# A change to a kernel

A Trainium2 kernel in Tile. Each change is traced through the code before it is run; then its result is given, and at the end why.

## The inputs

From the reference program:

~~~python
D_MODEL = 4096
BATCH = 1
SEQ = 256
DEPTH = 1
CHUNK = 64
GMLP_BLOCK = 128
GMLP_WIDTH = D_MODEL // 2
GMLP_GROUP_DIM = 128
GMLP_GROUPS = GMLP_WIDTH // GMLP_GROUP_DIM
DN_WIDTH = D_MODEL // 2
DN_HEAD_DIM = 128
DN_HEADS = DN_WIDTH // DN_HEAD_DIM
CONV_WIDTH = 4
NORM_EPS = 1e-6
IN_SIZES = (GMLP_WIDTH, GMLP_WIDTH, GMLP_WIDTH, 3 * DN_WIDTH, DN_WIDTH, DN_HEADS, DN_HEADS, D_MODEL, D_MODEL)
N_IN_COLS = 3 * GMLP_WIDTH + 4 * DN_WIDTH + 2 * DN_HEADS + 2 * D_MODEL
kernel_name = "hybrid_gmlp_gated_deltanet_trunk"
_first_inputs = setup_inputs
_narrow_inputs = setup_inputs
~~~

The reference program's inputs, by name, type and shape:

~~~text
x: float32 [1, 256, 4096]
norm_g: float32 [1, 4096]
w_in: float32 [1, 4096, 22560]
conv_w: float32 [1, 4, 6144]
a_log: float32 [1, 16]
dt_bias: float32 [1, 16]
dn_norm_g: float32 [1, 128]
ln_g: float32 [1, 2048]
ln_b: float32 [1, 2048]
w_s: float32 [1, 16, 128, 128]
b_s: float32 [1, 16, 128]
w_br_gmlp: float32 [1, 2048, 4096]
w_br_dn: float32 [1, 2048, 4096]
w_out: float32 [1, 4096, 4096]
final_g: float32 [4096]
~~~

## The kernel

This version passes the check below.

~~~python
from contextlib import ExitStack
import numpy as np
import concourse.bass as bass
import concourse.tile as tile
from concourse import mybir
from concourse._compat import with_exitstack
F32 = mybir.dt.float32
F32R = mybir.dt.float32r
AF = mybir.ActivationFunctionType
ALU = mybir.AluOpType
AX = mybir.AxisListType
PSUM = bass.MemoryType.PSUM
DRAM = bass.MemoryType.DRAM
P = 128
S = 256
D = 4096
KT = D // P
W = D // 2
NC = 512
EPS = 1e-6
U0, V0, ZG0, Q0, K0, VV0, ZD0, BA0, GG0, GD0 = (
    0, 2048, 4096, 6144, 8192, 10240, 12288, 14336, 14368, 18464)
KPD = 2
LEAD = 2
BLK = 64
TAIL = 4
class Job:
    def __init__(self, w, col, nk, src, done, before=None):
        self.w, self.col, self.nk, self.src = w, col, nk, src
        self.done, self.before = done, before
@with_exitstack
def trunk(ctx, tc, t):
    nc = tc.nc
    V, A, T, G = nc.vector, nc.scalar, nc.tensor, nc.gpsimd
    cst = ctx.enter_context(tc.tile_pool(name="cst", bufs=1))
    xtp = ctx.enter_context(tc.tile_pool(name="xtp", bufs=1))
    wp = ctx.enter_context(tc.tile_pool(name="wp", bufs=3))
    dr = ctx.enter_context(tc.tile_pool(name="dr", bufs=1, space=DRAM))
    pm = ctx.enter_context(tc.tile_pool(name="pm", bufs=6, space=PSUM))
    ps = ctx.enter_context(tc.tile_pool(name="ps", bufs=2, space=PSUM))
    def bank():
        return ps.tile([P, 512], F32, name="side")
    ng = cst.tile([P, KT], F32, name="ng")
    xs = [xtp.tile([P, 2, 4, S], F32R, name=f"xs{k}") for k in range(KT // 4)]
    ident = cst.tile([P, P], F32, name="ident")
    upr = cst.tile([P, P], F32, name="upr")
    low = cst.tile([P, P], F32, name="low")
    lowr = cst.tile([P, P], F32R, name="lowr")
    ones = cst.tile([P, P], F32, name="ones")
    half = cst.tile([P, 8], F32, name="half")
    rstd = cst.tile([P, 2], F32, name="rstd")
    dng = cst.tile([P, P], F32, name="dng")
    alog = cst.tile([P, 16], F32, name="alog")
    dtb = cst.tile([P, 16], F32, name="dtb")
    beta = cst.tile([P, 2, 16], F32, name="beta")
    gl = cst.tile([P, 2, 16], F32, name="gl")
    glh = cst.tile([P, 2, 16], F32R, name="glh")
    gll = cst.tile([P, 2, 16], F32R, name="gll")
    gam = cst.tile([P, 16], F32, name="gam")
    kdec = cst.tile([P, 16], F32, name="kdec")
    ygs = [dr.tile([P, 4, S], F32, name=f"ygs{c}") for c in range(4)]
    yds = [dr.tile([P, 4, S], F32, name=f"yds{c}") for c in range(4)]
    pres = {(q, g): dr.tile([S + 3, NC], F32, name=f"pre{q}{g}") for q in "kqv" for g in range(4)}
    sgs = [dr.tile([P, 2, NC], F32, name=f"sgs{c}") for c in range(16)]
    V.memset(ones, 1.0)
    V.memset(half, -0.5)
    def rs(out, in_, n):
        G.tensor_tensor(out=out, in0=in_, in1=half[:, 0:n], op=ALU.pow)
    lanes = [[], []]
    wait = [0, 0]
    def step():
        for i, q in enumerate(lanes):
            if wait[i] > 0:
                wait[i] -= 1
                continue
            while q:
                try:
                    n = next(q[0])
                    wait[i] = (n or 1) - 1
                    break
                except StopIteration:
                    q.pop(0)
    def drain(only=None):
        while any(q for i, q in enumerate(lanes) if only is None or i in only):
            step()
    def done_by(what):
        if lanes[0] or lanes[1]:
            print("unfinished before", what, [[g.__name__ for g in q] for q in lanes])
        drain()
    def heads(b):
        return b.rearrange("p (h e) -> p h e", h=4)
    pend = []
    def fetch(job, k, apart=False):
        raw = wp.tile([P, KPD, NC], F32, name="raw", bufs=5)
        src = job.w[k * P:(k + KPD) * P, job.col:job.col + NC].rearrange("(k p) c -> p k c", p=P)
        if apart:
            for kk in range(KPD):
                nc.sync.dma_start(out=raw[:, kk], in_=src[:, kk])
        else:
            nc.sync.dma_start(out=raw, in_=src)
        return raw
    def split0(raw):
        h = wp.tile([P, KPD, NC], F32R, name="wh")
        l = wp.tile([P, KPD, NC], F32R, name="wl")
        r = xraw.pop(0)
        for kk in range(KPD):
            A.copy(h[:, kk], raw[:, kk])
            V.tensor_tensor(out=l[:, kk], in0=raw[:, kk], in1=h[:, kk].bitcast(F32), op=ALU.subtract)
            split_xk(r, kk, kk)
        return h, l
    def split(raw, end=False):
        pool, tag = (pd, "e") if end else (wp, "")
        h = pool.tile([P, KPD, NC], F32R, name="wh" + tag, bufs=TAIL if end else 3)
        l = pool.tile([P, KPD, NC], F32R, name="wl" + tag, bufs=TAIL if end else 3)
        A.copy(h, raw)
        V.tensor_tensor(out=l, in0=raw, in1=h.bitcast(F32), op=ALU.subtract)
        return h, l
    def mms(job, k, h, l, acc, ms=(0, 1)):
        for kk in range(KPD):
            a, r = job.src(k + kk)
            f, e = k + kk == 0, k + kk == job.nk - 1
            for m in ms:
                xh = a[:, 0, r, m * P:(m + 1) * P]
                xl = a[:, 1, r, m * P:(m + 1) * P]
                T.matmul(acc[m], lhsT=xh, rhs=h[:, kk], start=f, stop=False)
                T.matmul(acc[m], lhsT=xh, rhs=l[:, kk], start=False, stop=False)
                T.matmul(acc[m], lhsT=xl, rhs=h[:, kk], start=False, stop=e)
    def stream():
        units = [(j, k) for j in jobs for k in range(0, j.nk, KPD)]
        raws, sp, acc, late = {}, {}, None, []
        for i in range(len(units) + LEAD):
            if i < len(units):
                j, k = units[i]
                if k == 0 and j.before:
                    j.before()
            if i == 0:
                for n in range(4):
                    raws[n] = fetch(*units[n], n == 0)
                    first_x(n)
            elif i + 3 < len(units):
                first_x(i + 3)
                raws[i + 3] = fetch(*units[i + 3])
            if i < len(units):
                if i == 0:
                    sp[i] = split0(raws.pop(i))
                else:
                    split_x(i)
                    sp[i] = split(raws.pop(i), i >= len(units) - TAIL)
            n = i - LEAD
            if n >= 0:
                j, k = units[n]
                if k == 0:
                    acc = [pm.tile([P, 512], F32, name="acc") for _ in range(2)]
                u = sp.pop(n)
                if n < len(units) - TAIL:
                    mms(j, k, *u, acc)
                    if k + KPD == j.nk:
                        j.done(acc)
                    step()
                else:
                    drain()
                    mms(j, k, *u, acc, (0,))
                    late.append((k, u))
        j.done(acc, 0)
        for k, u in late:
            mms(j, k, *u, acc, (1,))
        j.done(acc, 1)
    phb = ExitStack()
    pb = phb.enter_context(tc.tile_pool(name="pb", bufs=1))
    xraw = {}
    def first_x(i):
        if i < KT // KPD:
            xraw[i] = pb.tile([P, KPD, S], F32, name="xraw", bufs=4)
            src = t["xT"][i * KPD * P:(i + 1) * KPD * P, :].rearrange("(k p) s -> p k s", p=P)
            if i == 0:
                nc.scalar.dma_start(out=xraw[i][:, 0], in_=src[:, 0])
                nc.scalar.dma_start(out=ng, in_=t["norm_g"])
                nc.scalar.dma_start(out=xraw[i][:, 1], in_=src[:, 1])
            else:
                (nc.scalar if i < 4 else nc.sync).dma_start(out=xraw[i], in_=src)
    def split_x(i):
        if i < KT // KPD:
            r = xraw.pop(i)
            for kk in range(KPD):
                split_xk(r, kk, i * KPD + kk)
    def split_xk(r, kk, k):
        g = ng[:, k:k + 1]
        h, l = xs[k // 4][:, 0, k % 4], xs[k // 4][:, 1, k % 4]
        A.activation(h, r[:, kk], AF.Copy, scale=g)
        V.scalar_tensor_tensor(out=l, in0=r[:, kk], scalar=g, in1=h.bitcast(F32),
                               op0=ALU.mult, op1=ALU.subtract)
    lng = pb.tile([P, W], F32, name="lng")
    lnb = pb.tile([P, W], F32, name="lnb")
    wst = pb.tile([P, 16, P], F32, name="wst")
    bs = pb.tile([P, 16], F32, name="bs")
    vg = [pb.tile([P, W], F32, name=f"vg{m}") for m in range(2)]
    vsum = pb.tile([P, 8], F32, name="vsum")
    st = pb.tile([P, 16], F32, name="st")
    def norm_gen():
        yield 10
        G.dma_start(out=ident, in_=t["ident"])
        G.dma_start(out=upr, in_=t["upr"])
        G.dma_start(out=low, in_=t["low"])
        G.dma_start(out=dng, in_=t["dn_norm_g"].partition_broadcast(P))
        G.dma_start(out=alog, in_=t["a_log"].partition_broadcast(P))
        G.dma_start(out=dtb, in_=t["dt_bias"].partition_broadcast(P))
        yield 4
        V.tensor_copy(lowr, low)
        zz = pb.tile([3, NC], F32, name="zz")
        G.memset(zz, 0.0)
        yield 2
        for p in pres.values():
            G.dma_start(out=p[0:3], in_=zz)
        for m in range(2):
            for c in range(8):
                xt = pb.tile([P, NC], F32, name="xt", bufs=3)
                nc.sync.dma_start(out=xt, in_=t["x"][m * P:(m + 1) * P, c * NC:(c + 1) * NC])
                yield
                A.activation(xt, xt, AF.Square, accum_out=st[:, m * 8 + c:m * 8 + c + 1])
        yield
        ss = cst.tile([P, 2], F32, name="ss")
        V.tensor_reduce(out=ss, in_=st.rearrange("p (m c) -> p m c", m=2), axis=AX.X, op=ALU.add)
        V.tensor_scalar(out=ss, in0=ss, scalar1=1.0 / D, scalar2=EPS, op0=ALU.mult, op1=ALU.add)
        rs(rstd, ss, 2)
        yield
        G.dma_start(out=lng, in_=t["ln_g"].partition_broadcast(P))
        G.dma_start(out=lnb, in_=t["ln_b"].partition_broadcast(P))
        G.dma_start(out=wst, in_=t["w_sT"])
        G.dma_start(out=bs, in_=t["b_sT"])
        G.memset(wst[64:P, :, 0:64], 0.0)
        yield
    lanes[0].append(norm_gen())
    def done_v(c):
        def f(acc):
            def gen():
                for m in range(2):
                    A.activation(vg[m][:, c * NC:(c + 1) * NC], acc[m], AF.Gelu,
                                 scale=rstd[:, m:m + 1], accum_out=vsum[:, m * 4 + c:m * 4 + c + 1])
                yield
                if c == 3:
                    yield from ln_gen()
            lanes[0].append(gen())
        return f
    def ln_gen():
        mu = pb.tile([P, 2], F32, name="mu")
        s2 = pb.tile([P, 8], F32, name="s2")
        V.tensor_reduce(out=mu, in_=vsum.rearrange("p (m c) -> p m c", m=2), axis=AX.X, op=ALU.add)
        V.tensor_scalar(out=mu, in0=mu, scalar1=1.0 / W, scalar2=None, op0=ALU.mult)
        for m in range(2):
            for c in range(4):
                v = vg[m][:, c * NC:(c + 1) * NC]
                V.tensor_scalar(out=v, in0=v, scalar1=mu[:, m:m + 1], scalar2=None, op0=ALU.subtract)
                j = pb.tile([P, NC], F32, name="xt", bufs=3)
                A.activation(j, v, AF.Square, accum_out=s2[:, m * 4 + c:m * 4 + c + 1])
                yield
        r = pb.tile([P, 2], F32, name="r")
        V.tensor_reduce(out=r, in_=s2.rearrange("p (m c) -> p m c", m=2), axis=AX.X, op=ALU.add)
        V.tensor_scalar(out=r, in0=r, scalar1=1.0 / W, scalar2=EPS, op0=ALU.mult, op1=ALU.add)
        r2 = pb.tile([P, 2], F32, name="r2")
        rs(r2, r, 2)
        yield 2
        for c in range(4):
            for m in range(2):
                v = vg[m][:, c * NC:(c + 1) * NC]
                V.scalar_tensor_tensor(out=v, in0=v, scalar=r2[:, m:m + 1],
                                       in1=lng[:, c * NC:(c + 1) * NC], op0=ALU.mult, op1=ALU.mult)
                V.tensor_tensor(out=v, in0=v, in1=lnb[:, c * NC:(c + 1) * NC], op=ALU.add)
                yield
    gu = {}
    def done_u(c):
        def f(acc):
            u = pb.tile([P, 2, NC], F32, name="gu", bufs=2)
            gu[c] = u
            def gen():
                for m in range(2):
                    A.activation(u[:, m], acc[m], AF.Gelu, scale=rstd[:, m:m + 1])
                yield
            lanes[0].append(gen())
        return f
    def done_z(c):
        def f(acc):
            z = pb.tile([P, 2, NC], F32, name="zt", bufs=2)
            def gen():
                for m in range(2):
                    A.activation(z[:, m], acc[m], AF.Silu, scale=rstd[:, m:m + 1])
                yield
                u = gu.pop(c)
                for m in range(2):
                    V.tensor_tensor(out=z[:, m], in0=z[:, m], in1=u[:, m], op=ALU.mult)
                    b = bank()
                    for i in range(4):
                        g = c * 4 + i
                        T.matmul(b[:, i * P:(i + 1) * P], lhsT=wst[:, g], rhs=vg[m][:, g * P:(g + 1) * P],
                                 start=True, stop=True)
                    yield
                    for i in range(4):
                        g = c * 4 + i
                        o = z[:, m, i * P:(i + 1) * P]
                        V.scalar_tensor_tensor(out=o, in0=b[:, i * P:(i + 1) * P], scalar=bs[:, g:g + 1],
                                               in1=o, op0=ALU.add, op1=ALU.mult)
                    yield
                for m in range(2):
                    b = bank()
                    for i in range(4):
                        T.transpose(out=b[:, i * P:(i + 1) * P], in_=z[:, m, i * P:(i + 1) * P], identity=ident)
                    yield
                    y = pb.tile([P, 4, P], F32, name="yt", bufs=2)
                    A.copy(y, heads(b))
                    yield
                    nc.sync.dma_start(out=ygs[c][:, :, m * P:(m + 1) * P], in_=y)
            lanes[0].append(gen())
        return f
    def ba_gen():
        w = pb.tile([P, KT, 32], F32, name="baw")
        nc.sync.dma_start(out=w, in_=t["w_in"][:, BA0:BA0 + 32].rearrange("(k p) c -> p k c", p=P))
        yield 6
        hl = pb.tile([P, KT + 1, 2, 32], F32R, name="bahl")
        V.memset(hl[:, KT].bitcast(F32), 0.0)
        A.copy(hl[:, 0:KT, 0], w)
        yield
        V.tensor_tensor(out=hl[:, 0:KT, 1], in0=w, in1=hl[:, 0:KT, 0].bitcast(F32), op=ALU.subtract)
        yield 2
        b = bank()
        for k in range(KT):
            T.matmul(b, lhsT=hl[:, k:k + 2].rearrange("p k e c -> p (k e c)"), rhs=xs[k // 4][:, :, k % 4],
                     start=k == 0, stop=k == KT - 1)
            if k % 4 == 3:
                yield
        bt = pb.tile([BLK, 2, S], F32, name="bt")
        A.copy(bt, b[0:BLK].rearrange("p (e s) -> p e s", e=2))
        yield 2
        b = bank()
        for m in range(2):
            T.transpose(out=b[:, m * P:m * P + BLK], in_=bt[:, 0, m * P:(m + 1) * P], identity=ident[0:BLK, 0:BLK])
            T.transpose(out=b[:, m * P + BLK:(m + 1) * P], in_=bt[:, 1, m * P:(m + 1) * P],
                        identity=ident[0:BLK, 0:BLK])
        yield
        bv = b[:, 0:S].rearrange("p (m c) -> p m c", m=2)
        ba = pb.tile([P, 2, 32], F32, name="ba")
        A.copy(ba, bv[:, :, 32:64])
        V.tensor_tensor(out=ba, in0=ba, in1=bv[:, :, 64:96], op=ALU.add)
        V.tensor_tensor(out=ba, in0=ba, in1=bv[:, :, 0:32], op=ALU.add)
        z = pb.tile([P, 2, 16], F32, name="z")
        for m in range(2):
            A.activation(beta[:, m], ba[:, m, 0:16], AF.Sigmoid, scale=rstd[:, m:m + 1])
            V.scalar_tensor_tensor(out=z[:, m], in0=ba[:, m, 16:32], scalar=rstd[:, m:m + 1],
                                   in1=dtb, op0=ALU.mult, op1=ALU.add)
        yield
        zp = pb.tile([P, 2, 16], F32, name="zp")
        V.tensor_scalar(out=zp, in0=z, scalar1=0.0, scalar2=None, op0=ALU.max)
        u = pb.tile([P, 2, 16], F32, name="u")
        V.scalar_tensor_tensor(out=u, in0=zp, scalar=-2.0, in1=z, op0=ALU.mult, op1=ALU.add)
        A.activation(u, u, AF.Exp)
        ea = pb.tile([P, 16], F32, name="ea")
        A.activation(ea, alog, AF.Exp)
        yield
        q = pb.tile([P, 2, 16], F32, name="q")
        V.tensor_scalar(out=q, in0=u, scalar1=2.0, scalar2=None, op0=ALU.add)
        V.reciprocal(q, q)
        V.tensor_tensor(out=q, in0=q, in1=u, op=ALU.mult)
        q2 = pb.tile([P, 2, 16], F32, name="q2")
        V.tensor_tensor(out=q2, in0=q, in1=q, op=ALU.mult)
        p = pb.tile([P, 2, 16], F32, name="p")
        V.tensor_scalar(out=p, in0=q2, scalar1=1.0 / 19, scalar2=1.0 / 17, op0=ALU.mult, op1=ALU.add)
        for n in (15, 13, 11, 9, 7, 5, 3, 1):
            V.tensor_tensor(out=p, in0=p, in1=q2, op=ALU.mult)
            V.tensor_scalar(out=p, in0=p, scalar1=1.0 / n, scalar2=None, op0=ALU.add)
        V.tensor_tensor(out=p, in0=p, in1=q, op=ALU.mult)
        V.scalar_tensor_tensor(out=p, in0=p, scalar=2.0, in1=zp, op0=ALU.mult, op1=ALU.add)
        for m in range(2):
            V.scalar_tensor_tensor(out=gl[:, m], in0=p[:, m], scalar=-1.0, in1=ea, op0=ALU.mult, op1=ALU.mult)
        yield
        V.tensor_copy(glh, gl)
        V.tensor_tensor(out=gll, in0=gl, in1=glh.bitcast(F32), op=ALU.subtract)
        b = bank()
        T.matmul(b[:, 0:16], lhsT=upr, rhs=gl[:, 1], start=True, stop=True)
        T.matmul(b[:, 16:32], lhsT=low, rhs=gl[:, 0], start=True, stop=True)
        A.activation(gam, b[:, 0:16], AF.Exp)
        A.activation(kdec, b[:, 16:32], AF.Exp)
        yield
    pha = ExitStack()
    pa = None
    def open_a():
        nonlocal pa
        done_by("b")
        phb.close()
        pa = pha.enter_context(tc.tile_pool(name="pa", bufs=1))
    kTs, qTs, ktk, vtk, zgs = {}, {}, {}, {}, {}
    def tok4():
        return pa.tile([P, 2, NC], F32, name="tok4", bufs=4)
    def tmp2():
        return pa.tile([P, 4, P], F32, name="tmp2", bufs=4)
    def bc(a):
        return a.unsqueeze(2).broadcast_to([P, 4, P])
    def done_conv(kind, g):
        c0 = {"q": 0, "k": W, "v": 2 * W}[kind] + g * NC
        pre = pres[kind, g]
        def f(acc):
            def gen():
                x = (tok4() if kind == "q" else
                     pa.tile([P, 2, NC], F32, name=kind + "tok", bufs=2 if kind == "v" else 1))
                for m in range(2):
                    A.activation(x[:, m], acc[m], AF.Copy, scale=rstd[:, m:m + 1])
                yield
                nc.sync.dma_start(out=pre[3:].rearrange("(m p) c -> p m c", m=2), in_=x)
                yield
                for i in (3, 0, 1, 2):
                    cw = pa.tile([P, NC], F32, name="cw", bufs=2)
                    nc.sync.dma_start(out=cw, in_=t["conv_w"][i, c0:c0 + NC].partition_broadcast(P))
                    if i < 3:
                        h = tok4()
                        nc.sync.dma_start(out=h, in_=pre[i:i + S].rearrange("(m p) c -> p m c", m=2))
                    yield 2
                    for m in range(2):
                        if i == 3:
                            V.tensor_tensor(out=x[:, m], in0=x[:, m], in1=cw, op=ALU.mult)
                        else:
                            V.tensor_tensor(out=h[:, m], in0=h[:, m], in1=cw, op=ALU.mult)
                            V.tensor_tensor(out=x[:, m], in0=x[:, m], in1=h[:, m], op=ALU.add)
                yield
                A.activation(x, x, AF.Silu)
                if kind == "v":
                    vtk[g] = x
                    return
                ss = pa.tile([P, 2, 4], F32, name="ss" + kind)
                for m in range(2):
                    sq = tmp2()
                    A.activation(sq, heads(x[:, m]), AF.Square)
                    V.tensor_reduce(out=ss[:, m], in_=sq, axis=AX.X, op=ALU.add)
                yield
                sf = ss.rearrange("p m h -> p (m h)")
                V.tensor_scalar(out=sf, in0=sf, scalar1=EPS, scalar2=None, op0=ALU.add)
                r = pa.tile([P, 2, 4], F32, name="r" + kind)
                rf = r.rearrange("p m h -> p (m h)")
                rs(rf, sf, 8)
                if kind == "q":
                    G.tensor_scalar(out=rf, in0=rf, scalar1=float(P) ** -0.5, scalar2=None, op0=ALU.mult)
                yield 2
                xT = pa.tile([P, 4, S], F32, name=kind + "T")
                for m in range(2):
                    V.tensor_tensor(out=heads(x[:, m]), in0=heads(x[:, m]), in1=bc(r[:, m]), op=ALU.mult)
                    yield
                    b = bank()
                    for h in range(4):
                        T.transpose(out=b[:, h * P:(h + 1) * P], in_=x[:, m, h * P:(h + 1) * P], identity=ident)
                    yield
                    A.copy(xT[:, :, m * P:(m + 1) * P], heads(b))
                if kind == "k":
                    ktk[g], kTs[g] = x, xT
                else:
                    qTs[g] = xT
                    lanes[1].append(dn_gen(g))
                yield
            lanes[0].append(gen())
        return f
    def done_zd(g):
        def f(acc):
            z = pa.tile([P, 2, 4, P], F32, name="zg")
            zgs[g] = z
            def gen():
                for m in range(2):
                    A.activation(z[:, m], acc[m].rearrange("p (h e) -> p h e", h=4), AF.Silu,
                                 scale=rstd[:, m:m + 1])
                yield
                V.tensor_tensor(out=z.rearrange("p m h e -> p (m h) e"), in0=z.rearrange("p m h e -> p (m h) e"),
                                in1=dng.unsqueeze(1).broadcast_to([P, 8, P]), op=ALU.mult)
                yield
            lanes[0].append(gen())
        return f
    def dn_gen(g):
        kT, qT, kt, vt = kTs.pop(g), qTs.pop(g), ktk.pop(g), vtk.pop(g)
        h0 = g * 4
        bp = beta[:, :, h0:h0 + 4]
        nts, ats = [], []
        nscr = dr.tile([16, BLK, BLK], F32, name="nscr", bufs=2)
        for m in range(2):
            gh = pa.tile([P, 4, P], F32R, name="gh")
            gw = pa.tile([P, 4, P], F32R, name="gw")
            for dst, src in ((gh, glh), (gw, gll)):
                V.tensor_tensor(out=dst, in0=upr.unsqueeze(1).broadcast_to([P, 4, P]),
                                in1=bc(src.bitcast(F32)[:, m, h0:h0 + 4]), op=ALU.mult)
            yield 2
            b = bank()
            T.matmul(b, lhsT=lowr, rhs=gh.rearrange("p h e -> p (h e)"), start=True, stop=False)
            T.matmul(b, lhsT=lowr, rhs=gw.rearrange("p h e -> p (h e)"), start=False, stop=True)
            dt = tmp2()
            A.activation(dt, heads(b), AF.Exp)
            V.tensor_tensor(out=dt, in0=dt, in1=upr.unsqueeze(1).broadcast_to([P, 4, P]), op=ALU.mult)
            yield
            nt = pa.tile([P, 4, P], F32, name=f"nt{m}")
            at = pa.tile([P, 4, P], F32, name=f"at{m}")
            ms = slice(m * P, (m + 1) * P)
            for q in range(2):
                b = bank()
                for i in range(2):
                    h = q * 2 + i
                    T.matmul(b[:, i * S:i * S + P], lhsT=kT[:, h, ms], rhs=kT[:, h, ms], start=True, stop=True)
                    T.matmul(b[:, i * S + P:i * S + S], lhsT=kT[:, h, ms], rhs=qT[:, h, ms], start=True, stop=True)
                yield
                bv = b.rearrange("p (i c e) -> p i c e", i=2, c=2)
                for i in range(2):
                    h = q * 2 + i
                    V.scalar_tensor_tensor(out=nt[:, h], in0=bv[:, i, 0], scalar=bp[:, m, h:h + 1],
                                           in1=dt[:, h], op0=ALU.mult, op1=ALU.mult)
                V.tensor_tensor(out=at[:, q * 2:q * 2 + 2], in0=bv[:, :, 1], in1=dt[:, q * 2:q * 2 + 2], op=ALU.mult)
                yield
            nts.append(nt)
            ats.append(at)
        yield
        for m in range(2):
            for i in range(2):
                nc.sync.dma_start(
                    out=nscr.rearrange("(m i h) a b -> m i a h b", m=2, i=2)[m, i],
                    in_=nts[m][i * BLK:(i + 1) * BLK, :, i * BLK:(i + 1) * BLK])
        nl = pa.tile([P, BLK, BLK], F32, name="big")
        xs = pa.tile([P, 8, BLK], F32, name="xs")
        tm = pa.tile([P, 8, BLK], F32, name="tm")
        nc.sync.dma_start(out=xs, in_=t["delta"])
        yield 3
        for c in range(8):
            nc.sync.dma_start(out=nl[c * 16:(c + 1) * 16], in_=nscr)
            if c % 2:
                yield
        yield 4
        done = 0.0
        for j in range(BLK - 1):
            n = BLK - 1 - j
            tv = tm[:, :, 0:n]
            V.tensor_tensor(out=tv, in0=xs[:, :, j:j + 1].broadcast_to([P, 8, n]),
                            in1=nl[:, j, j + 1:].unsqueeze(1).broadcast_to([P, 8, n]), op=ALU.mult)
            V.tensor_tensor(out=xs[:, :, j + 1:], in0=xs[:, :, j + 1:], in1=tv, op=ALU.subtract)
            done += 2 * (8 * n / 0.96 + 70)
            if done > (700 if lanes[0] else 1100):
                done = 0.0
                yield
        xscr = dr.tile([16, BLK, BLK], F32, name="xscr", bufs=2)
        big = pa.tile([P, 8, 4, P], F32, name="big")
        xts, os, w, st_ = [big[:, 0], big[:, 1]], [big[:, 2], big[:, 3]], big[:, 4], big[:, 5]
        G.memset(big[:, 0:2], 0.0)
        yield 2
        for c in range(8):
            nc.sync.dma_start(out=xscr[:, c * 8:(c + 1) * 8], in_=xs[c * 16:(c + 1) * 16])
            if c % 2:
                yield
        yield 3
        for m in range(2):
            for i in range(2):
                nc.sync.dma_start(
                    out=xts[m][i * BLK:(i + 1) * BLK, :, i * BLK:(i + 1) * BLK],
                    in_=xscr.rearrange("(m i h) a b -> m i a h b", m=2, i=2)[m, i])
            yield
        yield 4
        for m in range(2):
            v, xt, nt, at, o = heads(vt[:, m]), xts[m], nts[m], ats[m], os[m]
            ms = slice(m * P, (m + 1) * P)
            if m == 1:
                b = bank()
                for h in range(4):
                    T.matmul(b[:, h * P:(h + 1) * P], lhsT=kT[:, h, ms], rhs=st_[:, h], start=True, stop=True)
                ks = tmp2()
                V.tensor_tensor(out=ks, in0=heads(b), in1=bc(gam[:, h0:h0 + 4]), op=ALU.mult)
                V.tensor_tensor(out=v, in0=v, in1=ks, op=ALU.subtract)
                yield 2
            b = bank()
            for h in range(4):
                T.matmul(b[:, h * P:(h + 1) * P], lhsT=xt[:, h], rhs=v[:, h], start=True, stop=True)
            y0 = tmp2()
            A.copy(y0[0:BLK], heads(b)[0:BLK])
            yield 2
            b = bank()
            for h in range(4):
                T.matmul(b[:, h * P:(h + 1) * P], lhsT=nt[0:BLK, h], rhs=y0[0:BLK, h], start=True, stop=True)
            V.tensor_tensor(out=v[BLK:P], in0=v[BLK:P], in1=heads(b)[BLK:P], op=ALU.subtract)
            yield 2
            b = bank()
            for h in range(4):
                T.matmul(b[:, h * P:(h + 1) * P], lhsT=xt[:, h], rhs=v[:, h], start=True, stop=True)
            V.tensor_tensor(out=w, in0=heads(b), in1=bc(bp[:, m]), op=ALU.mult)
            if m == 0:
                wk = tmp2()
                V.tensor_tensor(out=wk, in0=w, in1=bc(kdec[:, h0:h0 + 4]), op=ALU.mult)
            yield 2
            b = bank()
            for h in range(4):
                T.matmul(b[:, h * P:(h + 1) * P], lhsT=at[:, h], rhs=w[:, h], start=True, stop=True)
            if m == 0:
                A.copy(o, heads(b))
                yield
                b = bank()
                for h in range(4):
                    T.matmul(b[:, h * P:(h + 1) * P], lhsT=kt[:, 0, h * P:(h + 1) * P], rhs=wk[:, h], start=True, stop=True)
                A.copy(st_, heads(b))
                yield 2
            else:
                b2 = bank()
                for h in range(4):
                    T.matmul(b2[:, h * P:(h + 1) * P], lhsT=qT[:, h, ms], rhs=st_[:, h], start=True, stop=True)
                V.tensor_tensor(out=o, in0=heads(b2), in1=bc(gam[:, h0:h0 + 4]), op=ALU.mult)
                V.tensor_tensor(out=o, in0=o, in1=heads(b), op=ALU.add)
                yield 2
        s2 = pa.tile([P, 2, 4], F32, name="s2")
        for m in range(2):
            sq = tmp2()
            A.activation(sq, os[m], AF.Square)
            V.tensor_reduce(out=s2[:, m], in_=sq, axis=AX.X, op=ALU.add)
            yield
        V.tensor_scalar(out=s2, in0=s2, scalar1=1.0 / P, scalar2=EPS, op0=ALU.mult, op1=ALU.add)
        r = pa.tile([P, 2, 4], F32, name="r8")
        rs(r.rearrange("p m h -> p (m h)"), s2.rearrange("p m h -> p (m h)"), 8)
        yield
        zg = zgs.pop(g)
        for m in range(2):
            o = os[m]
            V.tensor_tensor(out=o, in0=o, in1=bc(r[:, m]), op=ALU.mult)
            V.tensor_tensor(out=o, in0=o, in1=zg[:, m], op=ALU.mult)
            yield
        for m in range(2):
            b = bank()
            for h in range(4):
                T.transpose(out=b[:, h * P:(h + 1) * P], in_=os[m][:, h], identity=ident)
            y = tmp2()
            A.copy(y, heads(b))
            yield 2
            nc.sync.dma_start(out=yds[g][:, :, m * P:(m + 1) * P], in_=y)
    def done_gate(i):
        def f(acc):
            z = (pc.tile([P, 2, NC], F32, name="sg", bufs=4) if pc else
                 tok4())
            def gen():
                for m in range(2):
                    A.activation(z[:, m], acc[m], AF.Sigmoid, scale=rstd[:, m:m + 1])
                yield
                nc.sync.dma_start(out=sgs[i], in_=z)
            lanes[0].append(gen())
        return f
    phc = ExitStack()
    pc = None
    ys = {}
    def open_c():
        nonlocal pc
        done_by("a")
        pha.close()
        pc = phc.enter_context(tc.tile_pool(name="pc", bufs=1))
        def gen():
            for i in range(8):
                yr = pc.tile([P, 4, S], F32, name="yr", bufs=1)
                nc.sync.dma_start(out=yr, in_=(ygs + yds)[i])
                ys[i] = pc.tile([P, 2, 4, S], F32R, name=f"ys{i}")
                yield 2
                A.copy(ys[i][:, 0], yr)
                yield
                V.tensor_tensor(out=ys[i][:, 1], in0=yr, in1=ys[i][:, 0].bitcast(F32), op=ALU.subtract)
                yield
        lanes[1].append(gen())
    sig, part = {}, {}
    def before_br(i):
        def f():
            sig[i] = pc.tile([P, 2, NC], F32, name="sg", bufs=4)
            nc.sync.dma_start(out=sig[i], in_=sgs[i])
        return f
    def done_br(i):
        d, second = i // 2, i % 2
        def f(acc):
            s = sig.pop(i)
            def gen():
                for m in range(2):
                    V.tensor_tensor(out=s[:, m], in0=acc[m], in1=s[:, m], op=ALU.mult)
                if not second:
                    part[d] = s
                    yield
                    return
                q = part.pop(d)
                for m in range(2):
                    V.tensor_tensor(out=s[:, m], in0=s[:, m], in1=q[:, m], op=ALU.add)
                yield
                for m in range(2):
                    b = bank()
                    for c in range(4):
                        T.transpose(out=b[:, c * P:(c + 1) * P], in_=s[:, m, c * P:(c + 1) * P], identity=ident)
                    ms = slice(m * P, (m + 1) * P)
                    A.copy(xs[d][:, 0, :, ms], heads(b))
                    V.tensor_tensor(out=xs[d][:, 1, :, ms], in0=heads(b), in1=xs[d][:, 0, :, ms].bitcast(F32),
                                    op=ALU.subtract)
                    yield
            lanes[0].append(gen())
        return f
    phd = ExitStack()
    pd = None
    fin = {}
    def open_d():
        nonlocal pd
        done_by("c")
        phc.close()
        pd = phd.enter_context(tc.tile_pool(name="pd", bufs=1))
        fin["o"] = [pd.tile([P, D], F32, name=f"fo{m}") for m in range(2)]
        fin["s"] = pd.tile([P, 16], F32, name="fs")
    xin = {}
    def before_out(c):
        def f():
            if c == 0:
                open_d()
            xin[c] = [pd.tile([P, NC], F32, name="xin", bufs=4) for _ in range(2)]
            for m in range(2):
                nc.sync.dma_start(out=xin[c][m], in_=t["x"][m * P:(m + 1) * P, c * NC:(c + 1) * NC])
            fin[c] = pd.tile([P, NC], F32, name="fg", bufs=2)
            nc.sync.dma_start(out=fin[c], in_=t["final_g"][c * NC:(c + 1) * NC].partition_broadcast(P))
        return f
    def done_out(c):
        cs = slice(c * NC, (c + 1) * NC)
        def one(acc, m):
            x = xin[c][m]
            V.tensor_tensor(out=x, in0=acc[m], in1=x, op=ALU.add)
            j = pd.tile([P, NC], F32, name="junk", bufs=2)
            A.activation(j, x, AF.Square, accum_out=fin["s"][:, m * 8 + c:m * 8 + c + 1])
            V.tensor_tensor(out=fin["o"][m][:, cs], in0=x, in1=fin[c], op=ALU.mult)
        def f(acc, only=None):
            if only is not None:
                one(acc, only)
                store(only)
                return
            def gen():
                for m in range(2):
                    one(acc, m)
                yield
            lanes[0].append(gen())
        return f
    def store(m):
        ss = pd.tile([P, 1], F32, name="ssf", bufs=2)
        V.tensor_reduce(out=ss, in_=fin["s"][:, m * 8:(m + 1) * 8], axis=AX.X, op=ALU.add)
        V.tensor_scalar(out=ss, in0=ss, scalar1=1.0 / D, scalar2=EPS, op0=ALU.mult, op1=ALU.add)
        r = pd.tile([P, 1], F32, name="rf", bufs=2)
        rs(r, ss, 1)
        for c in range(8):
            cs = slice(c * NC, (c + 1) * NC)
            o = fin["o"][m][:, cs]
            if c % 3 != 2:
                V.tensor_scalar(out=o, in0=o, scalar1=r, scalar2=None, op0=ALU.mult)
            else:
                A.activation(o, o, AF.Copy, scale=r)
            nc.sync.dma_start(out=t["out"][m * P:(m + 1) * P, cs], in_=o)
    def xsrc(k):
        return xs[k // 4], k % 4
    win = t["w_in"]
    jobs = []
    for c in range(4):
        jobs.append(Job(win, V0 + c * NC, KT, xsrc, done_v(c)))
    for c in range(4):
        jobs.append(Job(win, U0 + c * NC, KT, xsrc, done_u(c)))
        jobs.append(Job(win, ZG0 + c * NC, KT, xsrc, done_z(c)))
    for g in range(4):
        jobs.append(Job(win, VV0 + g * NC, KT, xsrc, done_conv("v", g)))
        jobs.append(Job(win, K0 + g * NC, KT, xsrc, done_conv("k", g)))
        jobs.append(Job(win, Q0 + g * NC, KT, xsrc, done_conv("q", g)))
        jobs.append(Job(win, ZD0 + g * NC, KT, xsrc, done_zd(g)))
        for i in range(g * 3, 16 if g == 3 else g * 3 + 3):
            d, second = i // 2, i % 2
            jobs.append(Job(win, (GD0 if second else GG0) + d * NC, KT, xsrc, done_gate(i),
                            open_c if i == 14 else None))
    for i in range(16):
        d, second = i // 2, i % 2
        jobs.append(Job(t["w_br_dn"] if second else t["w_br_gmlp"], d * NC, KT // 2,
                        (lambda k, s=second * 4: (ys[s + k // 4], k % 4)), done_br(i), before_br(i)))
    for c in range(8):
        jobs.append(Job(t["w_out"], c * NC, KT, xsrc, done_out(c), before_out(c)))
    def start_ba(acc, f=jobs[10].done):
        f(acc)
        lanes[1].append(ba_gen())
    jobs[10].done = start_ba
    def first_a(acc, f=jobs[12].done):
        open_a()
        f(acc)
    jobs[12].done = first_a
    stream()
    phd.close()
_SHAPES = {
    "xT": (D, S), "x": (S, D), "norm_g": (P, KT), "w_in": (D, 22560), "conv_w": (4, 3 * W),
    "a_log": (16,), "dt_bias": (16,), "dn_norm_g": (P,), "ln_g": (W,), "ln_b": (W,),
    "w_sT": (P, 16, P), "b_sT": (P, 16), "w_br_gmlp": (W, D), "w_br_dn": (W, D), "w_out": (D, D),
    "final_g": (D,), "ident": (P, P), "upr": (P, P), "low": (P, P), "delta": (P, 8, BLK),
}
def build():
    import concourse.bacc as bacc
    nc = bacc.Bacc("TRN2", target_bir_lowering=False, num_devices=1)
    aps = {n: nc.dram_tensor(n, s, F32, kind="ExternalInput").ap() for n, s in _SHAPES.items()}
    aps["out"] = nc.dram_tensor("out", (S, D), F32, kind="ExternalOutput").ap()
    with tile.TileContext(nc) as tc:
        trunk(tc, aps)
    return nc
def lay_out(i):
    c = np.ascontiguousarray
    f = {n: np.asarray(v) for n, v in i.items()}
    x = f["x"][0]
    ij = np.arange(P)
    lane = np.arange(P) // 16
    delta = np.zeros((P, 8, BLK), np.float32)
    for q in range(8):
        delta[ij, q, lane * 8 + q] = 1.0
    return {
        "xT": c(x.T), "x": c(x), "norm_g": c(f["norm_g"][0].reshape(KT, P).T), "w_in": c(f["w_in"][0]),
        "conv_w": c(f["conv_w"][0]),
        "a_log": c(f["a_log"][0]), "dt_bias": c(f["dt_bias"][0]), "dn_norm_g": c(f["dn_norm_g"][0]),
        "ln_g": c(f["ln_g"][0]), "ln_b": c(f["ln_b"][0]),
        "w_sT": c(f["w_s"][0].transpose(2, 0, 1)), "b_sT": c(f["b_s"][0].T),
        "w_br_gmlp": c(f["w_br_gmlp"][0]), "w_br_dn": c(f["w_br_dn"][0]), "w_out": c(f["w_out"][0]),
        "final_g": c(f["final_g"]),
        "ident": np.eye(P, dtype=np.float32),
        "upr": (ij[:, None] <= ij[None, :]).astype(np.float32),
        "low": (ij[:, None] > ij[None, :]).astype(np.float32),
        "delta": delta,
    }
def kernel(**inputs):
    from concourse.bass_utils import run_bass_kernel_spmd
    nc = build()
    res = run_bass_kernel_spmd(nc, [lay_out(inputs)], core_ids=[0])
    return np.asarray(res.results[0]["out"]).reshape(1, S, D)
~~~

## The check

Each version is built for the chip and then run in the instruction-level simulator with its race detector on. The run must end, and the outputs must be finite and agree with the reference within bounds. A version can fail by a data race, a semaphore race, a deadlock, NaN or inf, wrong values, a read of memory that it has not written, or a refusal by the build. The simulator fills memory that was never written with NaN and refuses most reads of bytes that still belong to an earlier tile. Tile gives a tile its slot at its first write; tiles of one tag take their slots in the order in which the code first writes them, while other ready work may be reordered; a deadlock over slots is found when the kernel is built.

## Change 1, to the kernel above

~~~diff
--- before.py
+++ after.py
@@ -41,6 +41,9 @@
     def bank():
         return ps.tile([P, 512], F32, name="side")
     ng = cst.tile([P, KT], F32, name="ng")
+    warm = cst.tile([P, 1], F32, name="warm")
+    V.memset(warm, 0.0)
+    A.copy(warm, warm)
     xs = [xtp.tile([P, 2, 4, S], F32R, name=f"xs{k}") for k in range(KT // 4)]
     ident = cst.tile([P, P], F32, name="ident")
     upr = cst.tile([P, P], F32, name="upr")
@@ -175,9 +178,9 @@
             if i == 0:
                 nc.scalar.dma_start(out=xraw[i][:, 0], in_=src[:, 0])
                 nc.scalar.dma_start(out=ng, in_=t["norm_g"])
-                nc.scalar.dma_start(out=xraw[i][:, 1], in_=src[:, 1])
+                nc.sync.dma_start(out=xraw[i][:, 1], in_=src[:, 1])
             else:
-                (nc.scalar if i < 4 else nc.sync).dma_start(out=xraw[i], in_=src)
+                nc.sync.dma_start(out=xraw[i], in_=src)
     def split_x(i):
         if i < KT // KPD:
             r = xraw.pop(i)
@@ -197,20 +200,8 @@
     vsum = pb.tile([P, 8], F32, name="vsum")
     st = pb.tile([P, 16], F32, name="st")
     def norm_gen():
-        yield 10
-        G.dma_start(out=ident, in_=t["ident"])
-        G.dma_start(out=upr, in_=t["upr"])
-        G.dma_start(out=low, in_=t["low"])
-        G.dma_start(out=dng, in_=t["dn_norm_g"].partition_broadcast(P))
-        G.dma_start(out=alog, in_=t["a_log"].partition_broadcast(P))
-        G.dma_start(out=dtb, in_=t["dt_bias"].partition_broadcast(P))
-        yield 4
-        V.tensor_copy(lowr, low)
-        zz = pb.tile([3, NC], F32, name="zz")
-        G.memset(zz, 0.0)
-        yield 2
-        for p in pres.values():
-            G.dma_start(out=p[0:3], in_=zz)
+        yield 16
+        nc.sync.dma_start(out=ident, in_=t["ident"])
         for m in range(2):
             for c in range(8):
                 xt = pb.tile([P, NC], F32, name="xt", bufs=3)
@@ -223,13 +214,32 @@
         V.tensor_scalar(out=ss, in0=ss, scalar1=1.0 / D, scalar2=EPS, op0=ALU.mult, op1=ALU.add)
         rs(rstd, ss, 2)
         yield
-        G.dma_start(out=lng, in_=t["ln_g"].partition_broadcast(P))
-        G.dma_start(out=lnb, in_=t["ln_b"].partition_broadcast(P))
-        G.dma_start(out=wst, in_=t["w_sT"])
-        G.dma_start(out=bs, in_=t["b_sT"])
+    def const_gen():
+        yield 36
+        nc.sync.dma_start(out=lng, in_=t["ln_g"].partition_broadcast(P))
+        yield 2
+        nc.sync.dma_start(out=lnb, in_=t["ln_b"].partition_broadcast(P))
+        yield 2
+        nc.sync.dma_start(out=wst, in_=t["w_sT"])
+        yield 2
         G.memset(wst[64:P, :, 0:64], 0.0)
-        yield
+        nc.sync.dma_start(out=bs, in_=t["b_sT"])
+        nc.sync.dma_start(out=dng, in_=t["dn_norm_g"].partition_broadcast(P))
+        yield 2
+        nc.sync.dma_start(out=alog, in_=t["a_log"].partition_broadcast(P))
+        nc.sync.dma_start(out=dtb, in_=t["dt_bias"].partition_broadcast(P))
+        yield 2
+        nc.sync.dma_start(out=upr, in_=t["upr"])
+        nc.sync.dma_start(out=low, in_=t["low"])
+        zz = pb.tile([3, NC], F32, name="zz")
+        G.memset(zz, 0.0)
+        yield 4
+        V.tensor_copy(lowr, low)
+        for p in pres.values():
+            nc.sync.dma_start(out=p[0:3], in_=zz)
+            yield
     lanes[0].append(norm_gen())
+    lanes[1].append(const_gen())
     def done_v(c):
         def f(acc):
             def gen():
~~~

### Trace

1. The diff, in order.
 - Hunk 1: new `cst` tile `warm` [P,1] F32, a Vector memset and a Scalar copy in place.
 - Hunk 2: in `first_x`, `xraw[0][:, 1]` and `xraw[1..3]` move from the scalar queue to the sync queue; `xraw[0][:, 0]` and `ng` stay on scalar.
 - Hunk 3: `norm_gen` loses the constant loads, `lowr`, `zz` and the `pres` zeroing; it begins `yield 16` and loads `ident` on sync.
 - Hunk 4: its tail loads of `lng`, `lnb`, `wst`, `bs` and the memset go into the new `const_gen`, with the constants from hunk 3. All the DMAs are on sync, and the generator is appended to `lanes[1]`.

2. `warm`. `V.memset(warm, 0.0)` writes all of [P,1]; `A.copy(warm, warm)` reads and rewrites those same 4 bytes per partition. Both engines may access SBUF, and the copy is an elementwise in-place of one element. Does the cross-engine pair need a wait? The tile framework records the write-then-read and places the semaphore. Nothing reads `warm` later.

3. Space for `warm`. The largest phase is `pb`, so a byte sum is due, per partition with 32-byte padding.
 - `cst`: 4,064 before the change.
 - `xs`: 8 × 8,192 = 65,536.
 - `wp`: raw 5 × 4,096 plus wh and wl 3 × 4,096 each = 45,056.
 - `pb` large tiles: xraw 8,192, lng and lnb 16,384, wst 8,192, vg 16,384, xt 6,144, zz 2,048, gu 8,192, zt 8,192, yt 4,096, baw 4,096, bahl 8,448, bt 2,048 = 92,416; small tiles about 1,376.
 - Total 208,448, and 208,480 with `warm`. The Trainium skill's SBUF page gives about 208 KiB usable, 212,992 bytes. About 4.4 KiB stays free. `zz` was in `pb` before as well, so it adds nothing.

4. `first_x` at trip i = 0. The sync order is now raw0 half 0, raw0 half 1, `xraw[0][:,1]`, raw1, xraw1, raw2, xraw2, raw3, xraw3. raw has 5 slots and xraw 4, so none of these waits for a release. At i = 1, `first_x(4)` takes the fifth xraw tile and needs xraw0's slot. Could the sync queue block on something queued behind itself? The release of xraw0 needs `split0`'s Scalar activations and Vector subtracts, whose inputs are raw0, both halves of xraw0 and `ng`. The first two are ahead on sync and `ng` is on scalar ahead of the activations, behind only the copy of `warm`, which waits on a Vector memset. No cycle. The halves go to disjoint bytes, and each reader gets a wait on its DMA's completion, not on queue order.

5. `norm_gen` timing. Step 1 meets `yield 16`, so wait = 15 and it resumes at step 17. In the old form 10, 4 and 2 give resumptions at 11, 15 and 17, so the x loop starts at the same step. Sixteen yields take steps 17 to 32; step 33 squares the last chunk and yields; step 34 reduces and calls `rs(rstd, ss, 2)`; step 35 ends the generator. `done_v(0)` was appended after unit 15, before step 16, and sits behind it in lane 0, so it runs at step 35, after `rstd` is written in code order. Formerly it ran at step 36.

6. Accumulator slots: `acc` has 6 slots, two a job, so job 3 at unit 48 needs job 0's pair. `done_v(0)` is emitted at step 35 and `done_v(1)` at step 36, well before that. Job 3's first writes therefore come after job 0's readers in code order.

7. `const_gen` by hand. Step 1 sets wait to 35. It resumes at step 37 for `lng`, 39 for `lnb`, 41 for `wst`, 43 for the memset with `bs` and `dng`, 45 for `alog` and `dtb`, 47 for `upr`, `low` and `zz`, and 51 for `lowr` and the first `pres`. `pres` has 3 × 4 = 12 entries, so the loop covers steps 51 to 62; step 63 finishes it. Lane 1 is then empty until `start_ba`, after job 10, at unit 175.

8. First readers against those steps.
 - `lng`, `lnb`: `ln_gen`, entered after `done_v(3)`, appended at unit 63; its use is past step 65, against 37 and 39.
 - `wst`, `bs`: `done_z(0)`, job 5, after unit 95, against 41 to 43.
 - `ident`: transposes in `done_z` and `ba_gen`, against 17.
 - `alog`, `dtb`, `upr`: `ba_gen`, after unit 175; `low`: `V.tensor_copy(lowr, low)` at step 51, against 47.
 - `dng`, `lowr`: `done_zd` and `dn_gen`, later still.
 - `pres`: `done_conv` from job 12 on, against 51 to 62.
 Every write precedes its first read in code, so no read can be taken as coming before any write.

9. `wst` and its memset: does the zeroing of `wst[64:P, :, 0:64]` land after the DMA? The DMA is emitted at step 41, the memset at 43, the same order as before, with a write-after-write on overlapping bytes that the framework turns into a wait on the completion semaphore. The causal mask survives.

10. `pres` across queues. The zero rows 0..2 are now written from the sync queue, and `done_conv` writes rows 3.. and reads `pre[i:i + S]` from the same queue. The skill's DMA page says one queue does not order a DMA that reads after one that writes; the completion semaphore does. `pres` entries are pool tiles in DRAM, so the dependence is tracked and waited on. `zz` is memset by GpSimd at step 47, before its DMA reads, and `done_by("b")` runs before `phb.close()`.

11. Engine legality and blocking. Partition broadcasts on sync are plain fp32 copies without cast or accumulation, which the hardware generator accepts; `lng` is one 8 KiB run a partition, far from 65,535 descriptors. On GpSimd the memset of `wst` waits for a DMA issued earlier, then `zz` follows; on sync the `pres` DMAs wait for `zz`. On Vector `lowr` waits for `low`, issued four steps earlier. All edges point backwards in code, so no cycle forms.

12. Weighing. No fault was met. The riskiest new access is the `pres` zero rows moved onto sync, read by the convolution; it is closed by `p[0:3]` being emitted at steps 51 to 62 on tracked DRAM tiles, long before job 12. The forecast is that it passes with unchanged values.

Verdict before the run: it passes the check (chance of passing: 95 in 100).

### Result

The version passed the check.

## Why change 1 passed

A near version read memory that it had not written, or went out of bounds:

~~~text
RuntimeError: Attempt to read data for sbuf tensor rstd_90 (id: 22) accessed memory that's uninitialized
~~~

From that version to this one:

~~~diff
--- before.py
+++ after.py
@@ -215,4 +215,6 @@
         rs(rstd, ss, 2)
         yield
+    def const_gen():
+        yield 36
         nc.sync.dma_start(out=lng, in_=t["ln_g"].partition_broadcast(P))
         yield 2
@@ -237,5 +239,6 @@
             nc.sync.dma_start(out=p[0:3], in_=zz)
             yield
-    lanes[1].append(norm_gen())
+    lanes[0].append(norm_gen())
+    lanes[1].append(const_gen())
     def done_v(c):
         def f(acc):
~~~

The order most easily lost is `rstd` before `done_v(0)`, whose `A.activation(..., scale=rstd[:, m:m + 1], ...)` must be traced after `rs(rstd, ss, 2)`. Unit 15 appends `done_v(0)` to `lanes[0]` just before step 16; `rs` comes at step 34. The line `lanes[0].append(norm_gen())` keeps the order: `step()` advances only `q[0]` of a lane, so `done_v(0)` starts at step 35, when `norm_gen` ends.

In the near version, `lanes[1].append(norm_gen())` left `lanes[0]` empty, so the activation was traced at step 16, while `norm_gen` was still inside `yield 16`. No earlier write existed for Tile to order it after, hence "sbuf tensor rstd_90 ... uninitialized".

Splitting off `const_gen` also keeps `norm_gen` short. Had the near version's single generator stood in lane 0 (not run), it would have ended near step 61, past step 49, where job 3 reuses job 0's `acc` slots. The constants in lane 1 finish at step 63; of their readers, `lng` comes after step 65 and `pres` only from job 12.

The deciding rule, trace order and lane order, comes from the code; the message confirms the missing write.

On a chip. No chip run of this version is shown, and a pass in the simulator leaves that open.

The trace in hindsight. The forecast was right. Step 5 decided it: `done_v(0)` "sits behind it in lane 0", at step 35 after `rs` at 34. Recounting confirms the steps 37 to 63 of `const_gen`, unit 175, and the 208,480 bytes.

Step 4 is false in two details. "The first two are ahead on sync": `xraw[0][:, 0]` is on the scalar queue. `ng` is "behind only the copy of `warm`": the DMA of `xraw[0][:, 0]` also precedes it there. Neither makes a cycle.

Step 12 named the `pres` rows as riskiest; the near run points to `rstd`. The pass settles, in the simulator, the doubts about slots, `wst` and `pres`.

To carry over. When work is moved between generator lanes that interleave by step, count for each value the step that writes it and the step that first reads it, and check which lane order keeps a reader queued behind its writer.
